# A change to a kernel

A Trainium2 kernel in raw Bass. Each change is traced through the code before it is run; then its result is given, and at the end why.

## The inputs

From the reference program:

~~~python
D_MODEL = 1024
BATCH = 1
SEQ = 1024
DEPTH = 2
DEC_BATCH = 8
DEC_SEQ = 1
PAST_LEN = 8192
PAGE_SIZE = 128
D_LRU = D_MODEL // 2
LRU_HEADS = 8
LRU_HD = D_LRU // LRU_HEADS
LRU_C = 8.0
CONV_W = 4
RET_HEADS = 4
RET_DK = D_MODEL // 16
RET_DV = 2 * RET_DK
D_RET = RET_HEADS * RET_DV
ROPE_BASE = 10000.0
SSD_HD = 64
D_SSD = D_MODEL // 2
SSD_HEADS = D_SSD // SSD_HD
SSD_GROUPS = 2
SSD_DSTATE = 128
SSD_CONV_DIM = D_SSD + 2 * SSD_GROUPS * SSD_DSTATE
D_MIX = D_LRU + D_RET + D_SSD
IN_SIZES = (D_LRU, D_LRU, RET_HEADS * RET_DK, RET_HEADS * RET_DK, D_RET, D_RET, D_SSD, SSD_CONV_DIM, SSD_HEADS)
D_IN = 2 * D_LRU + 2 * RET_HEADS * RET_DK + 2 * D_RET + D_SSD + SSD_CONV_DIM + SSD_HEADS
CHUNK = 128
D_FF = 128 * ((8 * D_MODEL // 3 + 127) // 128)
FFN_CONV_W = 3
EPS = 1e-6
kernel_name = 'hybrid_lru_retention_ssd_convffn_step'
~~~

The reference program's inputs, by name, type and shape:

~~~text
x_prompt: float32 [1, 1024, 1024]
x_sample: float32 [8, 1, 1024]
state_lru_conv: float32 [2, 8, 3, 512]
state_lru_h: float32 [2, 8, 512]
state_ret: float32 [2, 8, 4, 64, 128]
state_ssd_conv: float32 [2, 8, 3, 1024]
state_ssd: float32 [2, 8, 8, 64, 128]
state_ffn_conv: float32 [2, 8, 2, 2816]
norm_mix_g: float32 [2, 1024]
w_in: float32 [2, 1024, 4104]
lru_conv_w: float32 [2, 4, 512]
lru_conv_b: float32 [2, 512]
lru_wr: float32 [2, 8, 64, 64]
lru_br: float32 [2, 512]
lru_wi: float32 [2, 8, 64, 64]
lru_bi: float32 [2, 512]
lru_lambda: float32 [2, 512]
ret_norm_g: float32 [2, 4, 128]
ssd_conv_w: float32 [2, 4, 1024]
ssd_conv_b: float32 [2, 1024]
ssd_dt_bias: float32 [2, 8]
ssd_a_log: float32 [2, 8]
ssd_d: float32 [2, 8]
ssd_norm_g: float32 [2, 512]
w_out: float32 [2, 1536, 1024]
norm_ffn_g: float32 [2, 1024]
ffn_w_up: float32 [2, 1024, 5632]
ffn_conv_w: float32 [2, 3, 2816]
ffn_conv_b: float32 [2, 2816]
ffn_w_down: float32 [2, 2816, 1024]
norm_final_g: float32 [1024]
~~~

## The kernel

This version passes the check below. Parts that the changes do not touch are left out, as marked.

~~~python
from contextlib import ExitStack
import numpy as np
import concourse.bass as bass
from concourse import mybir
ALU = mybir.AluOpType
ACT = mybir.ActivationFunctionType
F32 = mybir.dt.float32
F32R = mybir.dt.float32r
AX_X = mybir.AxisListType.X
P = 128
D_MODEL, SEQ, DEPTH, DEC = 1024, 1024, 2, 8
PAST_LEN = 8192
T = SEQ + DEC
NG = 3
TG = T // NG
KD = D_MODEL // P
CHUNK = 128
NCH = SEQ // CHUNK
# ... lines 19 to 25 left out
EPS = 1e-6
# ... lines 27 to 32 left out
FIRST_ENTRIES, PER_BLOCK, LAST_ENTRIES = 8, 18, 22
# ... lines 34 to 91 left out
    for ms, points in zip(DURING, POINTS):
# ... lines 93 to 95 left out
        at, upto, done = {}, 0.0, 0.0
# ... lines 97 to 110 left out
        for point, _ in points:
# ... lines 112 to 119 left out
LOOPED = FB - 2
ENTRIES = FIRST_ENTRIES + PER_BLOCK * LOOPED + LAST_ENTRIES
PIECES = FIRST_ENTRIES + 22 * LOOPED + 26
DOWNS = KD * LOOPED + 12
# ... lines 124 to 129 left out
        self.nc, self.ctx, self.before = nc, ctx, before
        self.sems, self.count, self.at, self.delta = {}, {}, {}, {}
        self.loops, self.turns = [], {}
    def sem(self, kind):
        if kind not in self.sems:
            self.sems[kind] = self.ctx.enter_context(self.nc.semaphore(kind))
        return self.sems[kind]
    def on(self, kind, key=None, n=1):
        self.count[kind] = self.count.get(kind, 0) + n
        self.at[kind, key] = (self.count[kind], [x for x, _ in self.loops])
        return self.sem(kind), n
    def loop(self, name, turns, var):
        return _Loop(self, name, turns, var)
    def value(self, kind, key, last=False):
        src = self.before or self
        if (kind, key) not in src.at:
# ... lines 146 to 154 left out
    def after(self, kind, key=None):
        return self.sem(kind), self.value(kind, key)
class Line:
    def __init__(self, sg, kind):
        self.sg, self.kind, self.n = sg, kind, 0
    def step(self):
        self.n += 1
        return self.sg.on(self.kind, self.n)
    def last(self):
        return self.sg.after(self.kind, self.n)
def pick(tile, base, blk, stride, off, n=1):
    if isinstance(blk, int):
        at = base + blk * stride + off
# ... lines 168 to 185 left out
def build(nc, io, ctx, before):
    sg = Signals(nc, ctx, before)
    def sb(name, shape, dt=F32):
        return ctx.enter_context(nc.sbuf_tensor("sb_" + name, shape, dt))
    x = sb("x", [P, KD, T])
    w_raw = sb("w_raw", [P, 2, 1024])
    w_hi = sb("w_hi", [P, 2, 1024], F32R)
    w_lo = sb("w_lo", [P, 2, 1024], F32R)
# ... lines 194 to 197 left out
    rstd = sb("rstd", [P, T])
    raw = sb("raw", [P, 2, T + 3])
    par = sb("par", [P, NPAR])
    gains = sb("gains", [P, (2 * DEPTH + 1) * KD])
    ident = sb("ident", [P, P])[:]
    ones = sb("ones", [P, P])
    gf = sb("gf", [P, KD])
    small = sb("small", [P, 64])
    rt = sb("rt", [P, NCH + 1])
# ... lines 207 to 212 stand in the diff
        pt = mx("pt", [P, 6, T])
        h_hi = mx("h_hi", [P, KD, T], F32R)
        ch = mx("ch", [P, 3584])
        ev = mx("ev", [P, 2, T])
# ... lines 217 to 226 left out
    fpt = sb("fpt", [P, 2, T])
    rawx = sb("rawx", [P, 1024])
    wsum = sb("wsum", [P, 512])
    tab = sb("tab", [P, T])
    ps = ctx.enter_context(nc.psum_tensor("ps", [P, 8, 512], F32))
# ... lines 232 to 261 left out
    def g3(ap):
        return ap.rearrange("p (g n) -> p g n", g=NG)
# ... lines 264 to 268 left out
    M0 = 2
    LAST_IN = RING["in", INS[-1], NG - 1]
    def xt(u):
        return pt[:, 2:4, :] if u in (2, 4) else xt2[:]
    def values_ready(u):
        r = RING["in", TILE0[UNITS[u]] + 3, NG - 1]
        return sg.after(f"p_free{r % NB}", r)
    def Y(u):
        if u == 4:
            return h_hi[:, KD - 2:KD, :], h_lo[:, KD - 2:KD, :]
# ... lines 279 to 284 stand in the diff
        return ap.rearrange("p (g n) -> p g n", g=2)
    def pair_bank(b):
# ... lines 287 to 291 left out
    def w_place(t, e):
        r = e % 3
        return t[:, r // 2, 512 * (r % 2):512 * (r % 2) + 512]
# ... lines 295 to 300 left out
        sem, n = sg.sem(f"f_raw{f % 3}"), 16 * (f // 3 + 1)
# ... lines 302 to 308 left out
    def seen(kind, layer, b, n, ahead=0):
        per, first, step = STEPS[kind]
# ... lines 311 to 318 left out
    def d_freed(layer, b, n):
        if isinstance(b, int):
            return sg.sem("d_free"), layer * DOWNS + (b * KD + n + M0)
        return sg.sem("d_free"), layer * DOWNS + b * KD + (n + M0)
# ... lines 323 to 330 left out
    def h_cols(t, k, g):
        at = (I1 if k < 4 else I2) * 4 * H + (k % 4) * H
        if g == 0:
            return flat(t)[:, at:at + TG]
        if g == 2:
            return flat(t)[:, at + 4 * H + 2 * TG - H:at + 5 * H]
        step = 4 * H - TG
        return flat(t)[:, at + TG:at + TG + 2 * step].rearrange("p (a n) -> p a n", a=2)[:, :, 0:TG // 2]
    def h_row(t, k):
        i = I1 if k < 4 else I2
        return t[:, i:i + 2, k % 4, :]
    y2_hi = p_hi[:, I7].rearrange("p k n -> p (k n)").rearrange("p (j n) -> p j n", j=2)
# ... lines 343 to 351 stand in the diff
    block = ctx.enter_context(nc.Block())
    @block.sync
    def _(sp):
        def step():
            sp.sem_inc(sg.sem("sync_steps"), 1)
        sp.dma_start(w_raw[:, 0, :], io["w"][0]).then_inc(sg.sem("w_raw0"), 16)
        sp.dma_start(gains[:], io["gains"]).then_inc(*sg.on("gains_loaded", None, 16))
# ... lines 359 to 362 left out
        sp.dma_start(ident, io["con"][:, 0:P]).then_inc(*sg.on("ident_loaded", None, 16))
# ... lines 364 to 367 left out
        with sp.Fori(0, DEPTH) as layer, sg.loop("layer", DEPTH, layer):
# ... lines 369 to 374 left out
            def more(upto):
                while fill[0] < min(upto, MIXS):
                    weights(fill[0])
# ... lines 378 to 386 stand in the diff
                step()
                sp.dma_start(io["proj"][i], ev[:, EV[i], :]).then_inc(*sg.on(f"ev_stored{EV[i]}", i, 16))
# ... lines 389 to 614 left out
            sp.dma_start(w_raw[:, 1, :], io["w"][layer * SLOTS + (SLOTS + 1)]).then_inc(sg.sem("w_raw1"), 16)
            for j in range(2):
                sp.wait_ge(sg.sem(f"ffn_stored{j}"), layer * (16 * FB) + 16 * FB)
# ... lines 618 to 628 stand in the diff
        for kind in ("old_rows", "small_stored", "rows_stored", "ffn_stored0", "ffn_stored1", "y_stored0", "y_stored1"):
            sp.wait_ge(sg.sem(kind), (before or sg).count.get(kind, 16))
            step()
    @block.gpsimd
    def _(pool):
        pool.wait_ge(*sg.after("ones_ready"))
        pool.nop().then_inc(sg.sem("w_split_done"), FREE)
        def hi_of(o, a, cols):
            nc.gpsimd.tensor_tensor(o, a, ones[:, 0:1].to_broadcast([P, cols]), ALU.mult).then_inc(sg.sem("w_hi_done"), 1)
# ... lines 638 to 640 left out
        with pool.Fori(0, DEPTH) as layer, sg.loop("layer", DEPTH, layer):
            with pool.Fori(0, PAIRS - 1) as i, sg.loop("split", PAIRS - 1, i):
                for q in range(2):
# ... lines 644 to 647 left out
                    lo_of(w_lo[:, q, :], w_raw[:, q, :], w_hi[:, q, :]).then_inc(sg.sem("w_split_done"), 1)
            def lo(b, e, src):
                r = e if b is None else e + 2
                pool.wait_ge(*seen("f_hi", layer, b, e + 1))
                lo_of(w_place(w_lo, r), src, w_place(w_hi, r)).then_inc(sg.sem("f_lo"), 1)
            def los_done(b, e):
                pool.wait_ge(*seen("f_lo", layer, b, e))
            def sums_done(b, n):
# ... lines 656 to 693 left out
            def split_half(q, h, n):
# ... lines 695 to 697 left out
                return lo_of(w_lo[:, q, s], w_raw[:, q, s], w_hi[:, q, s])
# ... lines 699 to 701 left out
            pool.wait_ge(*seen("f_done", layer, LOOPED, turn(19)))
            split_half(0, 0, 2)
            pool.wait_ge(*seen("f_done", layer, LOOPED, turn(20)))
# ... lines 705 to 710 stand in the diff
        behind = []
        def weights_done():
            if behind:
                q, r = behind.pop()
                pe.wait_ge(*sg.after("p_ready", r))
                pe.nop().then_inc(sg.sem(f"w_used{q}"), 1)
        def three(o, wh, wl, ah, al, first, last):
            mm(o, wh, ah, start=first, stop=False)
            mm(o, wh, al, start=False, stop=False)
            return mm(o, wl, ah, start=False, stop=last)
# ... lines 721 to 724 left out
        def bank(r):
# ... lines 726 to 730 left out
        def in_piece(p):
            _, i, g = p
# ... lines 733 to 744 left out
        def out_piece(p):
            _, u, mo, g = p
# ... lines 747 to 753 left out
            yh, yl = Y(u)
# ... lines 755 to 761 left out
        def first_out_pieces(u, pieces):
# ... lines 763 to 766 left out
            yh, yl = Y(u)
# ... lines 768 to 782 left out
        def fin_piece(p):
            _, mo, g = p
# ... lines 785 to 789 left out
            for k in range(4):
                yh, yl = Y(4 + k // 2)
# ... lines 792 to 805 left out
        def token_sums(key, freed=None):
            for c in range(NCH + 1):
                s = slice(c * CHUNK, min((c + 1) * CHUNK, T))
                ins = mm(ps[0:s.stop - s.start, 7, c:c + 1], rstd[:, s], ones[:, 0:1], start=True, stop=True)
                if c == 0 and freed:
                    ins.then_inc(sg.sem(freed), 1)
            ins.then_inc(*sg.on("tok_sum", key))
# ... lines 813 to 873 left out
        def decode_s(u):
            for w in range(2):
                for h in range(4):
                    v = tok[0:8, w, 56 + 4 * u + h:57 + 4 * u + h].to_broadcast([8, 64])
                    c0, r0 = 256 + 16 * w + 8 * (h // 2), 64 * (h % 2)
# ... lines 879 to 929 left out
        def gates(u, j):
            pe.wait_ge(*sg.after("conv_done", (u, j)))
            for g in range(NG):
# ... lines 933 to 937 left out
                else:
                    pe.wait_ge(*sg.after("sig", (u - 1, 2 * NG + n - 2)))
# ... lines 940 to 947 left out
        for _ in range(20):
            mm(ps[:, 3, 0:128], ones[:], ones[:], start=True, stop=True)
        with pe.Fori(0, DEPTH) as layer, sg.loop("layer", DEPTH, layer):
            def tile_k(bank0, q, k, last):
                w = slice(k * P, (k + 1) * P)
                return three_wide(ps[:, bank0:bank0 + 3, :], w_hi[:, q, w], w_lo[:, q, w], h_hi[:, k, :], h_lo[:, k, :],
                                  k == 0, last)
            slot_ready(0)
            pe.wait_ge(sg.sem("d_free"), layer * DOWNS + (M0 - 1))
            for k in range(5):
                pe.wait_ge(sg.sem("h_split"), layer * KD + (k + 1))
                tile_k(4, 0, k, False)
            slot_ready(1)
# ... lines 961 to 979 stand in the diff
                for g, (c0, n) in enumerate(DT):
# ... lines 981 to 990 stand in the diff
            for c in range(NCH + 1):
                g, n = c // 3, min(CHUNK, T - c * CHUNK)
                q = slice(32 * g, 32 * g + 8)
                o = ps[0:n, 4 + g, 8 * (c % 3):8 * (c % 3) + 8]
                ins = mm(o, dtT[q, c % 3 * CHUNK:c % 3 * CHUNK + n], ident[q, 32 * g:32 * g + 8], start=True, stop=True)
# ... lines 996 to 998 left out
            for u in range(2):
                at = PLAN[u]
                if u == 1:
                    pe.wait_ge(*sg.after("da_ready"))
                    pe.wait_ge(*sg.after("sig", (0, 2 * NG - 1)))
                    mm(ps[:, 7, 128:192], C("causal", 0, 128), tok[:, 1, 0:64], start=True, stop=True)
                    mm(ps[:, 7, 192:256], ones[:], tok[:, 1, 0:64], start=True, stop=True).then_inc(*sg.on("cum_done"))
                run(at["pre"])
                if u == 1:
                    pe.wait_ge(*sg.after("cum_copied"))
                    mm(ps[0:64, 6, 0:128], tok[:, 2, 0:64], ident, start=True, stop=True).then_inc(*sg.on("cumT_done"))
# ... lines 1010 to 1034 left out
            def entry_ready(b, e):
                pe.wait_ge(*seen("f_lo", layer, b, e + 1))
            def product(b, bank0, e, panel):
                r = e + 2
                wh, wl = w_place(w_hi, r), w_place(w_lo, r)
# ... lines 1040 to 1046 left out
                ins.then_inc(sg.sem("f_done"), 1)
            def plain_tile(j):
# ... lines 1049 to 1051 left out
                for k in range(KD):
# ... lines 1053 to 1063 left out
                    if k % 4 == 3:
                        ins.then_inc(sg.sem("f_done"), 1)
                    if j == 1 and k == 3:
                        spread_rstd("ffn")
            def up_pair(b, pair):
# ... lines 1069 to 1073 left out
                else:
                    pe.wait_ge(*d_freed(layer, b, -1))
# ... lines 1076 to 1079 left out
                else:
                    pe.wait_ge(*seen("f_ev", layer, b, 0))
                    pe.wait_ge(*d_freed(layer, b, 0))
# ... lines 1083 to 1094 left out
            def down_piece(b, p, e, at, ys):
                if p < 2:
                    pe.wait_ge(*seen("f_ev", layer, b, 13 + p))
                else:
                    pe.wait_ge(*d_freed(layer, b, p - 1))
                wh, wl = w_place(w_hi, e + 2), w_place(w_lo, e + 2)
                n = 2 * len(ys)
                for k in range(n):
                    w = slice((at + k) * P, (at + k + 1) * P)
# ... lines 1104 to 1109 stand in the diff
                pe.wait_ge(*sg.after(f"p_free{b_}", last))
            token_sums("ffn")
            for j in range(1, 4):
                plain_tile(j)
            with pe.Fori(0, LOOPED) as b, sg.loop("ffn", LOOPED, b):
# ... lines 1115 to 1117 left out
                for p in range(KD):
                    if p % 2 == 0:
                        entry_ready(b, 14 + p // 2)
                    down_piece(b, p, 14 + p // 2, 2 * (p % 2), [Yf(False)])
# ... lines 1122 to 1124 left out
            for p in range(KD):
                if p == 4:
                    pe.wait_ge(*seen("f_split", layer, LOOPED, 2))
# ... lines 1128 to 1153 stand in the diff
        line = Line(sg, "act_line")
        def gain(m, g):
            return gains[:, g * KD + m:g * KD + m + 1] if isinstance(g, int) else gains[:, bass.ds(g * KD + m, 1)]
        def square(m, key):
            if m >= 2:
                act.wait_ge(*sg.after("sq_used", (key, m - 2)))
# ... lines 1160 to 1169 stand in the diff
            af(rt[:], rt[:], ACT.Sqrt).then_inc(*sg.on("tok_root", key))
        def root_table(u):
            af(small[:, 8 + u:9 + u], ones[:, 0:1], ACT.Sqrt)
        def y_free(u):
            if u == 4:
                act.wait_ge(*sg.after("p_ready", LAST_IN))
            elif u == 5:
                act.wait_ge(*sg.after("p_ready", RING["out", 3, KD - 1, NG - 1]))
            elif u > 0:
                act.wait_ge(*sg.after("p_ready", RING["out", u - 1, KD - 1, NG - 1]))
# ... lines 1180 to 1190 left out
        def tap_s(u, j):
# ... lines 1192 to 1196 left out
            af(tile, raw[:, j % 2, 3:T + 3], ACT.Identity, bias=A("ssd_b", t),
               scale=A("ssd_w", 4 * t + 3)).then_inc(*sg.on("tap", (u, j)))
        def tap_l(u, j):
            t = 2 * u + j
            act.wait_ge(*sg.after(f"raw_loaded{j}", (u, j)))
            af(pt[:, XC[u] + j, :], raw[:, j, 3:T + 3], ACT.Identity, bias=A("lru_b", t),
               scale=A("lru_w", 4 * t + 3)).then_inc(*sg.on("tap", (u, j)))
# ... lines 1204 to 1242 left out
        def widen_values(u):
            act.wait_ge(*sg.after("rope_done", u))
            act.wait_ge(*values_ready(u))
            for h in range(2):
                wide = raw[:, 1, 0:1024].rearrange("p (b h n) -> p b h n", b=DEC, h=2)[:, :, h, :]
# ... lines 1248 to 1257 left out
        def tail(u):
            act.wait_ge(*sg.after("sy_ready", u))
            if u < 4:
                act.wait_ge(*line.last())
                af(junk[0:8, :], ps[0:8, 6, 0:256], ACT.Square, accum_out=ss[0:8, 8:9]).then_inc(*sg.on("ss_done", u))
# ... lines 1263 to 1270 left out
            af(rr[:, 0:n], rr[:, 0:n], ACT.Sqrt).then_inc(*sg.on("rr_root", u))
# ... lines 1272 to 1275 left out
            yh, _ = Y(u)
# ... lines 1277 to 1282 left out
            for j in range(2):
                act.wait_ge(*sg.after("turned", (u, j)))
                af(yh[:, j, 0:SEQ].rearrange("p (a n) -> p a n", a=2), ps[:, 4 + 2 * j:6 + 2 * j, :], ACT.Identity,
                   scale=g[:, j:j + 1]).then_inc(*sg.on("y_hi", (u, j)))
# ... lines 1287 to 1295 left out
        af(rgc[:, 0, 0:1], ones[:, 0:1], ACT.Square)
        act.wait_ge(sg.sem("w_raw0"), 16)
        af(w_hi[:, 0, :], w_raw[:, 0, :], ACT.Identity).then_inc(*sg.on("first_hi", 0))
        act.wait_ge(*sg.after("gains_loaded"))
        for m in range(KD):
            if m == 5:
# ... lines 1302 to 1311 stand in the diff
            af(rgc[:, :, 1], rgc[:, :, 0], ACT.Exp, scale=-1.0).then_inc(*sg.on("lam_exp"))
# ... lines 1313 to 1323 stand in the diff
                q = slice(32 * g, 32 * g + 8)
                ins = af(dtT[q, 0:n], ps[q, 3, 0:n], ACT.Identity)
            ins.then_inc(*sg.on("dt_taken"))
            act.wait_ge(*sg.after("tok_spread", "mix"))
            af(rstd[:, 512:1024], ps[:, 3, :], ACT.Identity).then_inc(*sg.on("rstd_half"))
# ... lines 1329 to 1333 left out
            af(tok[:, 3, :], tok[:, 3, :], ACT.Exp, scale=-1.0).then_inc(*sg.on("dt_exp"))
            for u in range(2):
                if u == 1:
# ... lines 1337 to 1343 left out
                    af(tok[0:64, 3:5, 0:64], ps[0:64, 6, 0:128].rearrange("p (a n) -> p a n", a=2),
                       ACT.Identity).then_inc(*sg.on("cumT_ready"))
                    act.wait_ge(*sg.after("small_stored", (0, 1)))
                    act.wait_ge(*sg.after("y_split", 0))
                for j in range(2):
                    t = 2 * u + j
                    for g in range(NG):
# ... lines 1351 to 1354 left out
                        af(pt[:, 4 + j, gc(g)], ps[:, b0 + 1, 0:TG], ACT.Sigmoid,
                           bias=A("bi", t)).then_inc(*sg.on("sig", (u, n)))
# ... lines 1357 to 1359 left out
                act.wait_ge(*sg.after("sig", (u, 2 * NG - 1)))
                for j in range(2):
                    t = 2 * u + j
                    af((T0, T1)[j], pt[:, RG[u] + j, :], ACT.Tanh, scale=rgc[:, t, 3:4]).then_inc(*sg.on("tanh", (u, j)))
                    act.wait_ge(*sg.after("tanh", (u, j)))
                    af(pt[:, RG[u] + j, :], pt[:, RG[u] + j, :], ACT.Exp,
                       scale=rgc[:, t, 4:5]).then_inc(*sg.on("r_exp", (u, j)))
                    act.wait_ge(*sg.after("r_exp", (u, j)))
                    act.wait_ge(*sg.after("gated", (u, j)))
                    af(pt[:, XC[u] + j, :], pt[:, RG[u] + j, :], ACT.Square).then_inc(*sg.on("r_square", (u, j)))
# ... lines 1370 to 1428 left out
            def hi_row(m):
                af(h_row(p_hi, m), x[:, m, :].rearrange("p (a n) -> p a n", a=2), ACT.Identity,
                   scale=gf[:, m:m + 1]).then_inc(*sg.on("pn_hi", ("h", m)))
# ... lines 1432 to 1503 left out
            def tap(b, blk, tag, j):
                act.wait_ge(*seen("f_gate", layer, b, j + 1))
                wt = A_dyn(blk, j)
                af(fpt[:, j, :], raw[:, j, 2:T + 2], ACT.Identity, bias=wt[3],
                   scale=wt[2]).then_inc(*sg.on("ffn_tap", (tag, j)))
# ... lines 1509 to 1532 left out
            def next_block(b):
                for e in range(3):
                    hi(b, e, 1)
                act.wait_ge(*seen("f_done", layer, b, 0, 1))
# ... lines 1537 to 1554 left out
            act.wait_ge(*seen("f_done", layer, None, 1))
# ... lines 1556 to 1576 left out
            def next_tile(m):
                act.wait_ge(*d_freed(layer, LOOPED, 5 + m))
                refresh(m, layer * 2 + 2, "next")
            next_tile(0)
            hi(LOOPED, 19)
            next_tile(1)
            next_tile(2)
# ... lines 1584 to 1592 stand in the diff
        line = Line(sg, "dve_line")
        stt = v.scalar_tensor_tensor
        def add_square(m, key):
            dve.wait_ge(*sg.after("sq_tile", (key, m)))
            if m == 0:
                v.tensor_copy(rstd[:], ev[:, 0, :]).then_inc(*sg.on("sq_used", (key, 0)))
# ... lines 1599 to 1604 stand in the diff
        def part(m, g, key):
            dve.wait_ge(*sg.after("h_hi", (key, m)))
            gp = gains[:, bass.ds(g * KD + m, 1)] if not isinstance(g, int) else gains[:, g * KD + m:g * KD + m + 1]
            stt(h_lo[:, m, :], x[:, m, :], gp, h_hi[:, m, :].bitcast(F32),
                ALU.mult, ALU.subtract).then_inc(sg.sem("h_split"), 1)
        def token_norm(key, sums):
            dve.wait_ge(*sg.after("tok_sum", key))
            v.tensor_scalar(rt[:, 0:NCH], sums[:, 0:NCH], 1.0 / D_MODEL, EPS, ALU.mult, ALU.add)
            v.tensor_scalar(rt[0:DEC, NCH:NCH + 1], sums[0:DEC, NCH:NCH + 1], 1.0 / D_MODEL, EPS, ALU.mult,
                            ALU.add).then_inc(*sg.on("tok_ms", key))
            dve.wait_ge(*sg.after("tok_root", key))
            v.reciprocal(rt[:], rt[:]).then_inc(*sg.on("tok_rstd", key))
        def take_rstd():
            dve.wait_ge(*sg.after("tok_spread", "mix"))
            v.tensor_copy(rstd[:, 0:512], ps[:, 7, :])
            dve.wait_ge(*sg.after("rstd_half"))
            v.tensor_copy(rstd[:, SEQ:T], ps[:, 4, 400:408]).then_inc(*sg.on("rstd_ready", "mix"))
            dve.wait_ge(*sg.after("rstd_ready", "mix"))
        def evict(p):
# ... lines 1624 to 1626 left out
            if p[0] == "in":
                _, i, g = p
# ... lines 1629 to 1637 left out
                v.tensor_tensor(into, o, rstd[:, gc(g)], ALU.mult).then_inc(*sg.on(f"p_free{r % NB}", r))
            else:
                mo, g = p[-2:]
                v.tensor_tensor(x[:, mo, gc(g)], o, x[:, mo, gc(g)], ALU.add).then_inc(*sg.on(f"p_free{r % NB}", r))
# ... lines 1642 to 1671 left out
        def rope_cos(u, j):
# ... lines 1673 to 1679 left out
            stt(raw[:, j, 0:T], raw[:, j, 0:T], sc, T1, ALU.mult, ALU.mult)
        def rope_sin(u, j):
            sc = 1.0 if j == 0 else RET_DK ** -0.5
            stt(pt[:, j, :], pt[:, j, :], sc, T0, ALU.mult, ALU.mult).then_inc(*line.step())
        def rope_sum(u, j):
            dve.wait_ge(*line.last())
            ins = v.tensor_tensor(pt[:, j, :], pt[:, j, :], raw[:, j, 0:T], ALU.add)
# ... lines 1687 to 1694 stand in the diff
            rope_sum(u, j)
        def masked_queries(u):
            v.memset(qm, 0.0).then_inc(*line.step())
            dve.wait_ge(*line.last())
            for h in range(2):
                q = slice(64 * h, 64 * h + 64)
# ... lines 1701 to 1833 left out
        def tail(u):
# ... lines 1835 to 1844 left out
            v.tensor_scalar(rr[:, 0:n], ss[:, 0:n], 1.0 / w, EPS, ALU.mult, ALU.add).then_inc(*sg.on("rr_ms", u))
            dve.wait_ge(*sg.after("rr_root", u))
            v.reciprocal(rr[:, 0:n], rr[:, 0:n]).then_inc(*line.step())
# ... lines 1848 to 1852 left out
            for j in range(2):
# ... lines 1854 to 1858 left out
                v.tensor_tensor(o, o, ro.unsqueeze(2).to_broadcast([P, NCH, 128]), ALU.mult).then_inc(*sg.on("scaled", (u, j)))
# ... lines 1860 to 1864 left out
            yh, yl = Y(u)
# ... lines 1866 to 1884 left out
            if u == 4:
                pre = PLAN[5]["pre"]
                run(pre[:2])
                rope_sin(5, 1)
                run(pre[2:4])
# ... lines 1890 to 1895 stand in the diff
        v.nop().then_inc(sg.sem("d_free"), M0)
        v.nop().then_inc(sg.sem("par_free"), FREE)
        def first_lo(q):
# ... lines 1899 to 1902 left out
            v.tensor_tensor(w_lo[:, q, :], w_raw[:, q, :], w_hi[:, q, :].bitcast(F32),
                            ALU.subtract).then_inc(sg.sem("w_split_done"), 1)
        first_lo(0)
        dve.wait_ge(*sg.after("gains_loaded"))
        for m in range(KD):
# ... lines 1908 to 1921 stand in the diff
                                 gains[:, bass.ds(layer * (2 * KD), KD)].unsqueeze(2).to_broadcast([P, KD, SSD_H]),
                                 ALU.mult).then_inc(*sg.on("wdt_ready"))
            for kind, tiles in (("ssd", 8), ("lru", 4)):
                pv = A(kind + "_prev", 0, 24 * tiles).rearrange("p (t k b) -> p t k b", t=tiles, k=3)
                w = A(kind + "_w", 0, 4 * tiles).rearrange("p (t f) -> p t f", f=4)[:, :, 0:3]
                v.tensor_tensor(pv, pv, w.unsqueeze(3).to_broadcast([P, tiles, 3, DEC]), ALU.mult).then_inc(*line.step())
# ... lines 1928 to 1930 left out
            def log1p(e, s, s2, p):
                v.tensor_scalar(s, e, 2.0, None, ALU.add).then_inc(*line.step())
                dve.wait_ge(*line.last())
                v.reciprocal(s, s).then_inc(*line.step())
# ... lines 1935 to 1941 left out
                for n in (15, 13, 11, 9, 7, 5, 3):
                    stt(p, p, 1.0 / n, s2, ALU.add, ALU.mult).then_inc(*line.step())
                    dve.wait_ge(*line.last())
                stt(p, p, 1.0, s, ALU.add, ALU.mult).then_inc(*line.step())
# ... lines 1946 to 1954 left out
            v.tensor_scalar(rgc[:, :, 3], rgc[:, :, 2], 8.0, None, ALU.mult).then_inc(*line.step())
            dve.wait_ge(*line.last())
# ... lines 1957 to 1966 stand in the diff
            dve.wait_ge(*line.last())
            bias = A("dt_bias", 0, 8)
            for g in range(NG):
                n = 3 if g < 2 else 2
                o = tok[:, 2, 24 * g:24 * g + 8 * n].rearrange("p (c h) -> p c h", h=8)
                ins = v.tensor_tensor(o, ps[:, 4 + g, 0:8 * n].rearrange("p (c h) -> p c h", h=8),
                                      rt[:, 3 * g:3 * g + n].unsqueeze(2).to_broadcast([P, n, 8]), ALU.mult)
# ... lines 1974 to 1977 left out
            v.tensor_tensor(o, o, bias.unsqueeze(1).to_broadcast([P, 8, 8]), ALU.add).then_inc(*sg.on("dt_in"))
# ... lines 1979 to 1985 left out
            stt(tok[:, 1, :].rearrange("p (c h) -> p c h", h=8), tok[:, 0, :].rearrange("p (c h) -> p c h", h=8),
                     -1.0, small[:, 0:8].unsqueeze(1).to_broadcast([P, 9, 8]), ALU.mult, ALU.mult).then_inc(*sg.on("da_ready"))
# ... lines 1988 to 1990 left out
            for u in range(2):
# ... lines 1992 to 2010 left out
                for j in range(2):
                    dve.wait_ge(*sg.after("sig", (u, NG * j + NG - 1)))
# ... lines 2013 to 2098 left out
            def gp(m):
# ... lines 2100 to 2157 left out
            def piece_done(b, n, ahead=0):
                dve.wait_ge(*seen("f_done", layer, b, n, ahead))
# ... lines 2160 to 2244 left out
            def down(b, p, mo):
                piece_done(b, 15 + p)
                v.tensor_tensor(g3(x[:, mo, :]), down_bank(p)[:, :, 0:TG], g3(x[:, mo, :]),
                                ALU.add).then_inc(sg.sem("d_free"), 1)
# ... lines 2249 to 2251 left out
            v.tensor_copy(rstd[:, SEQ:T], ps[:, 4, 400:408]).then_inc(*sg.on("rstd_ready", "ffn"))
# ... lines 2253 to 2294 left out
            y_rest(LOOPED, 0, y2_hi, y2_lo, 0).then_inc(sg.sem("f_split"), 1)
            y_rest(LOOPED, 0, y2_hi, y2_lo, 1).then_inc(sg.sem("f_split"), 1)
            for p in range(2, 4):
# ... lines 2298 to 2332 stand in the diff
    log_g = np.log1p(-np.exp2(-5.0 - np.arange(RET_H, dtype=f8)))
    i = np.arange(CHUNK, dtype=f8)
# ... lines 2335 to 2448 left out
    d["gains"] = np.concatenate(g + [tiles(i["norm_final_g"])], axis=1)
# ... lines 2450 to 2478 left out
        at = np.argsort(order)
# ... lines 2480 to 2498 left out
    io = {k: nc.dram_tensor(k, a.shape, F32, kind="ExternalInput").ap() for k, a in arrays.items()}
    for k, shape in OUTS.items():
        io[k] = nc.dram_tensor(k, shape, F32, kind="ExternalOutput").ap()
# ... lines 2502 to 2509 left out
    before = program(bacc.Bacc("TRN2", target_bir_lowering=False, num_devices=1, dynamic_dma_scratch_size=1024), arrays, None)
# ... lines 2511 to 2514 left out
~~~

## The check

Each version is built for the chip and then run in the instruction-level simulator with its race detector on. The run must end, and the outputs must be finite and agree with the reference within bounds. A version can fail by a data race, a semaphore race, a deadlock, NaN or inf, wrong values, a read of memory that it has not written, or a refusal by the build. The simulator fills memory that was never written with NaN and refuses most reads of bytes that still belong to an earlier tile.

## Change 1, to the kernel above

~~~diff
--- before.py
+++ after.py
@@ -207,6 +207,7 @@
     ss = sb("ss", [P, 2 * NCH + 2])
     rr = sb("rr", [P, 2 * NCH + 2])
     rgc = sb("rgc", [P, 4, 6])
+    eps = sb("eps", [P, 2])
     with ExitStack() as mixer:
         def mx(name, shape, dt=F32):
             return mixer.enter_context(nc.sbuf_tensor("sb_" + name, shape, dt))
@@ -279,6 +280,12 @@
         return y_hi[:], y_lo[:]
     DT = [(0, 384), (384, 384), (768, T - 768)]
     dtT = ch[:, 3072:3456]
+    LAST_CHUNKS = [(0, 128, 256), (384, 512, 640), (768, 896, T - CHUNK)]
+    POOL_TILES = [(5, 6), (5, 6), (5,)]
+    def tg(g):
+        return slice(DT[g][0], DT[g][0] + DT[g][1])
+    def sums_ready(layer):
+        return sg.sem("sums_part"), layer * NG + NG
     n0, n1 = slice(0, H), slice(H, T)
     ta, tb = tab[:, n0], tab[:, n1]
     def g2(ap):
@@ -343,9 +350,9 @@
     y2_lo = p_lo[:, I7].rearrange("p k n -> p (k n)").rearrange("p (j n) -> p j n", j=2)
     P1_BANK, P5_BANK, P2_BANK, P6_BANK = (6, 4), (4, 6), 2, 0
     def out_tile(m):
-        return ev[:, m, :] if m < 2 else pt[:, m - 2, :]
-    def parts(m):
-        return [slice(0, 512), slice(512, T)] if m in (0, KD - 1) else [slice(0, T)]
+        return fpt[:, m - 5, :] if m in (5, 6) else raw[:, 0, 0:T] if m == 7 else pt[:, m, :]
+    def y_tiles(g):
+        return [m for m in range(KD) if m not in POOL_TILES[g]]
     fourths = [panel4[:, k, :] for k in range(4)]
     def Yf(last):
         return (y2_hi, y2_lo) if last else (y_hi[:], y_lo[:])
@@ -378,9 +385,9 @@
                     fill[0] += 1
             def spill(i):
                 if i == 24:
-                    sp.wait_ge(*sg.after("t0_scaled"))
+                    sp.wait_ge(*sg.after("tile_scaled", 0))
                 elif i == 25:
-                    sp.wait_ge(*sg.after("t1_scaled"))
+                    sp.wait_ge(*sg.after("tile_scaled", 1))
                 else:
                     last = RING["in", i, NG - 1]
                     sp.wait_ge(*sg.after(f"p_free{last % NB}", last))
@@ -618,11 +625,11 @@
                 step()
         for name in ("lru", "ssd", "ffn"):
             sp.dma_start(io[f"o_{name}_old"], io[f"i_{name}_old"]).then_inc(*sg.on("old_rows", None, 16))
-        for m in range(KD):
-            for n, s in enumerate(parts(m)):
-                sp.wait_ge(*sg.after("y_ready", (m, n)))
+        for g in range(NG):
+            for m in y_tiles(g):
+                sp.wait_ge(*sg.after("y_ready", (m, g)))
                 step()
-                sp.dma_start(io["y"][m][:, s], out_tile(m)[:, s]).then_inc(*sg.on(f"y_stored{m % 2}", (m, n), 16))
+                sp.dma_start(io["y"][m][:, tg(g)], out_tile(m)[:, tg(g)]).then_inc(*sg.on("y_stored0", (m, g), 16))
         for q in range(2):
             sp.wait_ge(sg.sem(f"w_raw{q}"), 16 * (DEPTH * PAIRS + 1))
             step()
@@ -705,6 +712,12 @@
             split_half(0, 1, 3).then_inc(sg.sem("w_split_done"), 1)
             pool.wait_ge(*seen("f_done", layer, LOOPED, turn(21)))
             split_half(1, 0, 4).then_inc(sg.sem("w_split_done"), 1)
+        for g in range(NG):
+            pool.wait_ge(*sg.after("rstd_half", ("last", g)))
+            for m in POOL_TILES[g]:
+                pool.wait_ge(*sg.after("rstd_half", ("y", m)))
+                nc.gpsimd.tensor_tensor(out_tile(m)[:, tg(g)], out_tile(m)[:, tg(g)], tab[:, tg(g)],
+                                        ALU.mult).then_inc(*sg.on("y_pool", (m, g)))
     @block.tensor
     def _(pe):
         mm = nc.tensor.matmul
@@ -961,19 +974,21 @@
             pe.wait_ge(sg.sem("d_free"), layer * DOWNS + M0)
             for k in range(5):
                 tile_k(0, 1, k, False)
+            pe.wait_ge(sg.sem("h_split"), layer * KD + 6)
+            tile_k(0, 1, 5, False)
             for k in range(5, KD):
                 pe.wait_ge(sg.sem("h_split"), layer * KD + (k + 1))
                 ins = tile_k(4, 0, k, k == KD - 1)
-            ins.then_inc(*sg.on("t0_ready"))
-            for k in range(5, KD):
+            ins.then_inc(*sg.on("tile_ready", 0))
+            for k in range(6, KD):
                 ins = tile_k(0, 1, k, k == KD - 1)
-                if k == 5:
+                if k == 6:
                     ins.then_inc(sg.sem("w_used0"), 1)
-            ins.then_inc(*sg.on("t1_ready"))
+            ins.then_inc(*sg.on("tile_ready", 1))
             pe.wait_ge(*sg.after("ident_loaded"))
             pe.wait_ge(*sg.after("const_loaded"))
             pe.wait_ge(*sg.after("ones_ready"))
-            pe.wait_ge(*sg.after("sums_done"))
+            pe.wait_ge(*sums_ready(layer))
             token_sums("mix", "w_used1")
             pe.wait_ge(*sg.after("wdt_ready"))
             for k in range(KD):
@@ -981,10 +996,10 @@
                     ins = mm(ps[32 * g:32 * g + 8, 3, 0:n], A("wdt", 8 * k, 8), x[:, k, c0:c0 + n],
                              start=k == 0, stop=k == KD - 1)
             ins.then_inc(*sg.on("dt_done"))
-            pe.wait_ge(*sg.after("t1_free"))
+            pe.wait_ge(*sg.after("tile_free", 1))
             run([("in", 26, 0)])
             pe.wait_ge(*sg.after("dt_taken"))
-            pe.wait_ge(*sg.after("t0_free"))
+            pe.wait_ge(*sg.after("tile_free", 0))
             spread_rstd("mix")
             run([("in", 26, 1)])
             pe.wait_ge(*sg.after("rstd_ready", "mix"))
@@ -1104,6 +1119,18 @@
                     yh, yl = ys[k // 2]
                     ins = three_wide(down_bank(p), wh[:, w], wl[:, w], yh[:, k % 2, :], yl[:, k % 2, :], k == 0, k == n - 1)
                 ins.then_inc(sg.sem("f_done"), 1)
+            def last_piece():
+                wh, wl = w_place(w_hi, 23), w_place(w_lo, 23)
+                for g in range(NG):
+                    for k in range(4):
+                        w = slice(k * P, (k + 1) * P)
+                        yh, yl = Yf(k >= 2)
+                        ins = three(ps[:, g, 0:DT[g][1]], wh[:, w], wl[:, w], yh[:, k % 2, tg(g)], yl[:, k % 2, tg(g)],
+                                    k == 0, k == 3)
+                    if g < NG - 1:
+                        ins.then_inc(*sg.on("last_part", g))
+                    else:
+                        ins.then_inc(sg.sem("f_done"), 1)
             plain_tile(0)
             for b_ in range(NB):
                 last = max(r for r in RING.values() if r % NB == b_)
@@ -1128,26 +1155,30 @@
                 if p % 2 == 0:
                     entry_ready(LOOPED, 14 + p // 2)
                 down_piece(LOOPED, p, 14 + p // 2, 2 * (p % 2), [Yf(p >= 4)])
-            for p in range(KD, 12):
+            for p in range(KD, 11):
                 entry_ready(LOOPED, 10 + p)
                 down_piece(LOOPED, p, 10 + p, 0, [Yf(False), Yf(True)])
-        pe.wait_ge(*sg.after("sq_used", ("next", KD - 2)))
-        token_sums("most")
-        pe.wait_ge(*sg.after("sq_tile", ("next", KD - 1)))
-        for c in range(NCH + 1):
-            s = slice(c * CHUNK, min((c + 1) * CHUNK, T))
-            ins = mm(ps[0:s.stop - s.start, 3, c:c + 1], ev[:, 1, s], ones[:, 0:1], start=True, stop=True)
-        ins.then_inc(*sg.on("tok_sum", "last"))
-        pe.wait_ge(sg.sem("d_free"), DEPTH * DOWNS + M0)
-        for _ in range(4):
-            mm(ps[:, 4, 0:128], ones[:], ones[:], start=True, stop=True)
-        pe.wait_ge(*sg.after("tok_rstd", "last"))
-        for c in range(NCH + 1):
-            n = min(CHUNK, T - c * CHUNK)
-            o = ps[:, c // 4, (c % 4) * CHUNK:(c % 4) * CHUNK + n]
-            ins = nc.tensor.transpose(o, rt[0:n, c:c + 1].to_broadcast([n, P]), ident[0:n, 0:n])
-            if c in (3, NCH):
-                ins.then_inc(*sg.on("spread", c // 4 - c // NCH))
+            entry_ready(LOOPED, 21)
+            pe.wait_ge(*d_freed(layer, LOOPED, 10))
+            last_piece()
+        def last_sums(g):
+            pe.wait_ge(*sg.after("sums_part", ("next", g)))
+            for n, c0 in enumerate(LAST_CHUNKS[g]):
+                ins = mm(ps[:, 7, NG * g + n:NG * g + n + 1], rstd[:, c0:c0 + CHUNK], ones[:, 0:1], start=True, stop=True)
+            ins.then_inc(*sg.on("tok_sum", ("last", g)))
+        def last_spread(g):
+            pe.wait_ge(*sg.after("tok_rstd", ("last", g)))
+            for n, c0 in enumerate(LAST_CHUNKS[g]):
+                at = c0 - DT[g][0]
+                ins = nc.tensor.transpose(ps[:, g, at:at + CHUNK], rt[:, NG * g + n:NG * g + n + 1].to_broadcast([P, P]),
+                                          ident)
+            ins.then_inc(*sg.on("spread", g))
+        last_sums(0)
+        last_sums(1)
+        last_spread(0)
+        last_sums(2)
+        last_spread(1)
+        last_spread(2)
     @block.scalar
     def _(act):
         af = nc.scalar.activation
@@ -1160,10 +1191,12 @@
             af(ev[:, m % 2, :], x[:, m, :], ACT.Square).then_inc(*sg.on("sq_tile", (key, m)))
         def part(m, g, key):
             af(h_hi[:, m, :], x[:, m, :], ACT.Identity, scale=gain(m, g)).then_inc(*sg.on("h_hi", (key, m)))
+        def last_square(g, key):
+            if g == 0:
+                act.wait_ge(*sg.after("sq_used", (key, KD - 3)))
+            af(ev[:, 1, tg(g)], x[:, KD - 1, tg(g)], ACT.Square).then_inc(*sg.on("sq_tile", (key, "last", g)))
         def refresh(m, g, key):
             square(m, key)
-            if m == KD - 2:
-                act.wait_ge(sg.sem("f_done"), layer * PIECES + PIECES)
             part(m, g, key)
         def root(key):
             act.wait_ge(*sg.after("tok_ms", key))
@@ -1302,10 +1335,15 @@
                 act.wait_ge(sg.sem("w_raw1"), 16)
                 af(w_hi[:, 1, :], w_raw[:, 1, :], ACT.Identity).then_inc(*sg.on("first_hi", 1))
             act.wait_ge(*sg.after(f"x_loaded{m}"))
-            part(m, 0, "start")
-        for m in range(KD):
+            if m < KD - 2:
+                part(m, 0, "start")
+        for m in range(KD - 1):
             square(m, "start")
+        for g in range(NG):
+            last_square(g, "start")
         with act.Fori(0, DEPTH) as layer, sg.loop("layer", DEPTH, layer):
+            for m in (KD - 2, KD - 1):
+                part(m, layer * 2, "top")
             act.wait_ge(*sg.after("par_loaded"))
             af(rgc[:, :, 0], A("lam", 0, 4), ACT.Abs).then_inc(*line.step())
             act.wait_ge(*line.last())
@@ -1313,11 +1351,11 @@
             af(small[:, 0:8], A("a_log", 0, 8), ACT.Exp).then_inc(*sg.on("a_exp"))
             af(gf[:], gains[:, bass.ds((layer * 2 + 1) * KD, KD)], ACT.Identity).then_inc(*sg.on("gf_ready"))
             act.wait_ge(sg.sem("h_split"), layer * KD + KD)
-            act.wait_ge(*sg.after("sums_done"))
-            act.wait_ge(*sg.after("t0_ready"))
-            af(g3(ev[:, 0, :]), ps[:, 4:7, 0:TG], ACT.Identity).then_inc(*sg.on("t0_free"))
-            act.wait_ge(*sg.after("t1_ready"))
-            af(g3(ev[:, 1, :]), ps[:, 0:3, 0:TG], ACT.Identity).then_inc(*sg.on("t1_free"))
+            act.wait_ge(*sums_ready(layer))
+            act.wait_ge(*sg.after("tile_ready", 0))
+            af(g3(ev[:, 0, :]), ps[:, 4:7, 0:TG], ACT.Identity).then_inc(*sg.on("tile_free", 0))
+            act.wait_ge(*sg.after("tile_ready", 1))
+            af(g3(ev[:, 1, :]), ps[:, 0:3, 0:TG], ACT.Identity).then_inc(*sg.on("tile_free", 1))
             root("mix")
             act.wait_ge(*sg.after("dt_done"))
             for g, (_, n) in enumerate(DT):
@@ -1584,9 +1622,35 @@
             hi(LOOPED, 20)
             next_tile(3)
             hi(LOOPED, 21)
-            for m in range(4, KD):
+            for m in (4, 5):
                 next_tile(m)
-        root("last")
+            act.wait_ge(*d_freed(layer, LOOPED, 5 + KD - 2))
+            square(KD - 2, "next")
+            af(eps[:, 1:2], ones[:, 0:1], ACT.Sqrt)
+            for g in range(NG):
+                act.wait_ge(*(sg.after("sq_used", ("x", g)) if g < NG - 1 else d_freed(layer, LOOPED, 5 + KD - 1)))
+                last_square(g, "next")
+        def copy_rstd(g):
+            act.wait_ge(*sg.after("spread", g))
+            af(tab[:, tg(g)], ps[:, g, 0:DT[g][1]], ACT.Identity).then_inc(*sg.on("rstd_half", ("last", g)))
+        def last_root(g):
+            act.wait_ge(*sg.after("tok_sum", ("last", g)))
+            af(rt[:, NG * g:NG * g + NG], ps[:, 7, NG * g:NG * g + NG], ACT.Sqrt, scale=1.0 / D_MODEL,
+               bias=eps[:, 0:1]).then_inc(*sg.on("tok_root", ("last", g)))
+        def store_pool(g):
+            for m in POOL_TILES[g]:
+                act.wait_ge(*sg.after("y_pool", (m, g)))
+                act.dma_start(io["y"][m][:, tg(g)], out_tile(m)[:, tg(g)]).then_inc(*sg.on("y_stored1", (m, g), 16))
+        for m in (5, 6):
+            af(out_tile(m), x[:, m, :], ACT.Identity, scale=gain(m, 2 * DEPTH)).then_inc(*sg.on("rstd_half", ("y", m)))
+        last_root(0)
+        last_root(1)
+        copy_rstd(0)
+        last_root(2)
+        copy_rstd(1)
+        copy_rstd(2)
+        for g in range(NG):
+            store_pool(g)
     @block.vector
     def _(dve):
         v = nc.vector
@@ -1599,6 +1663,11 @@
             else:
                 dve.wait_ge(*sg.after("sq_used", (key, m - 1)))
                 v.tensor_tensor(rstd[:], rstd[:], ev[:, m % 2, :], ALU.add).then_inc(*sg.on("sq_used", (key, m)))
+        def last_add(g, key):
+            dve.wait_ge(*sg.after("sq_tile", (key, "last", g)))
+            if g == 0:
+                dve.wait_ge(*sg.after("sq_used", (key, KD - 2)))
+            v.tensor_tensor(rstd[:, tg(g)], rstd[:, tg(g)], ev[:, 1, tg(g)], ALU.add).then_inc(*sg.on("sums_part", (key, g)))
         def refresh(m, g, key):
             add_square(m, key)
             part(m, g, key)
@@ -1687,8 +1756,6 @@
             if (u, j) in ((4, 1), (5, 0)):
                 ins.then_inc(*sg.on("rope_done", u))
                 dve.wait_ge(*sg.after("rope_done", u))
-            else:
-                ins.then_inc(*sg.on("rope_half", u))
         def rope(u, j):
             rope_cos(u, j)
             rope_sin(u, j)
@@ -1890,6 +1957,7 @@
                 rope_sum(5, 1)
         v.memset(rt[:], 1.0)
         v.memset(ss[:], 1.0)
+        v.memset(eps[:], EPS)
         v.memset(rr[:], 1.0).then_inc(*line.step())
         v.memset(ones[:], 1.0).then_inc(*sg.on("ones_ready"))
         dve.wait_ge(*line.last())
@@ -1908,14 +1976,15 @@
             if m == 5:
                 first_lo(1)
             dve.wait_ge(*sg.after(f"x_loaded{m}"))
-            part(m, 0, "start")
+            if m < KD - 2:
+                part(m, 0, "start")
         for m in range(KD - 1):
             add_square(m, "start")
+        for g in range(NG):
+            last_add(g, "start")
         with dve.Fori(0, DEPTH) as layer, sg.loop("layer", DEPTH, layer):
-            dve.wait_ge(sg.sem("sq_tile"), layer * KD + KD)
-            dve.wait_ge(sg.sem("sq_used"), layer * KD + (KD - 1))
-            v.tensor_tensor(rstd[:], rstd[:], ev[:, 1, :], ALU.add).then_inc(*sg.on("sums_done"))
-            v.nop().then_inc(*sg.on("sq_used", "mix"))
+            for m in (KD - 2, KD - 1):
+                part(m, layer * 2, "top")
             dve.wait_ge(*sg.after("par_loaded"))
             v.tensor_tensor(A("wdt", 0, 64).rearrange("p (k h) -> p k h", h=SSD_H),
                                  A("wdt", 0, 64).rearrange("p (k h) -> p k h", h=SSD_H),
@@ -1957,10 +2026,10 @@
             v.tensor_scalar(rgc[:, :, 4], rgc[:, :, 2], -8.0, None, ALU.mult).then_inc(*sg.on("lam_ready"))
             token_norm("mix", ps[:, 7, 0:NCH + 1])
             take_rstd()
-            dve.wait_ge(*sg.after("t0_free"))
-            v.tensor_tensor(ev[:, 0, :], ev[:, 0, :], rstd[:], ALU.mult).then_inc(*sg.on("t0_scaled"))
-            dve.wait_ge(*sg.after("t1_free"))
-            v.tensor_tensor(ev[:, 1, :], ev[:, 1, :], rstd[:], ALU.mult).then_inc(*sg.on("t1_scaled"))
+            dve.wait_ge(*sg.after("tile_free", 0))
+            v.tensor_tensor(ev[:, 0, :], ev[:, 0, :], rstd[:], ALU.mult).then_inc(*sg.on("tile_scaled", 0))
+            dve.wait_ge(*sg.after("tile_free", 1))
+            v.tensor_tensor(ev[:, 1, :], ev[:, 1, :], rstd[:], ALU.mult).then_inc(*sg.on("tile_scaled", 1))
             run(in_tile(26))
             dve.wait_ge(*sg.after("dt_turned"))
             v.memset(tok[:, 2, :], 0.0).then_inc(*line.step())
@@ -2298,35 +2367,42 @@
                 down(LOOPED, p, p)
             dve.wait_ge(*seen("f_split", layer, LOOPED, 2))
             v.nop().then_inc(*sg.on("par_free"))
-            for mo in range(KD):
+            for mo in range(KD - 1):
                 if mo < 4:
                     dve.wait_ge(*d_freed(layer, LOOPED, mo + 1))
-                if mo == KD - 1:
-                    add_square(mo - 1, "next")
                 down(LOOPED, 4 + mo, mo)
-                if mo == KD - 1:
-                    part(mo - 1, layer * 2 + 2, "next")
-                elif mo >= 1:
+                if mo >= 1:
                     refresh(mo - 1, layer * 2 + 2, "next")
-            part(KD - 1, layer * 2 + 2, "next")
-        dve.wait_ge(*sg.after("tok_sum", "most"))
-        v.tensor_scalar(rt[:, 0:NCH], ps[:, 7, 0:NCH], 1.0 / D_MODEL, EPS, ALU.mult, ALU.add)
-        v.tensor_scalar(rt[0:DEC, NCH:NCH + 1], ps[0:DEC, 7, NCH:NCH + 1], 1.0 / D_MODEL, EPS, ALU.mult,
-                        ALU.add).then_inc(*line.step())
-        dve.wait_ge(*line.last())
-        dve.wait_ge(*sg.after("tok_sum", "last"))
-        stt(rt[:, 0:NCH], ps[:, 3, 0:NCH], 1.0 / D_MODEL, rt[:, 0:NCH], ALU.mult, ALU.add)
-        stt(rt[0:DEC, NCH:NCH + 1], ps[0:DEC, 3, NCH:NCH + 1], 1.0 / D_MODEL, rt[0:DEC, NCH:NCH + 1], ALU.mult,
-            ALU.add).then_inc(*sg.on("tok_ms", "last"))
-        dve.wait_ge(*sg.after("tok_root", "last"))
-        v.reciprocal(rt[:], rt[:]).then_inc(*sg.on("tok_rstd", "last"))
-        wide = ps[:, 0:3, :].rearrange("p a n -> p (a n)")
-        for m in range(KD):
-            gp = gains[:, 2 * DEPTH * KD + m:2 * DEPTH * KD + m + 1]
-            for n, s in enumerate(parts(m)):
-                if m == 0:
-                    dve.wait_ge(*sg.after("spread", n))
-                stt(out_tile(m)[:, s], x[:, m, s], gp, wide[:, s], ALU.mult, ALU.mult).then_inc(*sg.on("y_ready", (m, n)))
+            add_square(KD - 2, "next")
+            for g in range(NG):
+                if g < NG - 1:
+                    dve.wait_ge(*sg.after("last_part", g))
+                else:
+                    piece_done(LOOPED, 15 + 11)
+                xg = x[:, KD - 1, tg(g)]
+                ins = v.tensor_tensor(xg, ps[:, g, 0:DT[g][1]], xg, ALU.add)
+                if g < NG - 1:
+                    ins.then_inc(*sg.on("sq_used", ("x", g)))
+                else:
+                    ins.then_inc(sg.sem("d_free"), 1)
+                last_add(g, "next")
+        def last_rstd(g):
+            dve.wait_ge(*sg.after("tok_root", ("last", g)))
+            v.reciprocal(rt[:, NG * g:NG * g + NG], rt[:, NG * g:NG * g + NG]).then_inc(*sg.on("tok_rstd", ("last", g)))
+        def scale_out(g, ms):
+            for m in ms:
+                gp = gains[:, 2 * DEPTH * KD + m:2 * DEPTH * KD + m + 1]
+                stt(out_tile(m)[:, tg(g)], x[:, m, tg(g)], gp, ps[:, g, 0:DT[g][1]], ALU.mult,
+                    ALU.mult).then_inc(*sg.on("y_ready", (m, g)))
+        last_rstd(0)
+        last_rstd(1)
+        dve.wait_ge(*sg.after("spread", 0))
+        scale_out(0, y_tiles(0)[:2])
+        last_rstd(2)
+        scale_out(0, y_tiles(0)[2:])
+        for g in (1, 2):
+            dve.wait_ge(*sg.after("spread", g))
+            scale_out(g, y_tiles(g))
     return sg
 def constants():
     f8 = np.float64
~~~

### Trace

1. The hunks, in order.
   - `eps` [P,2] is added to SBUF.
   - `LAST_CHUNKS`, `POOL_TILES`, `tg` and `sums_ready` are new.
   - `out_tile` moves to pt 0..4, fpt 0..1 and raw[:,0].
   - SP: spill waits are renamed, and y is stored per third g.
   - GpSimd: new products of fpt with tab.
   - PE: k=5 of tile 1 moves earlier, `last_piece` writes banks 0..2, and the final sums go to bank 7 and the transposes to banks 0..2.
   - ACT: parts 6 and 7 move to the layer top, and the last square runs in thirds. The tail gains sqrt, copies to tab and DMA stores.
   - DVE: `sums_part` replaces `sums_done`, `rope_half` goes, and there is a new tail.

2. h_split count. The start now gives 6 increments, each layer top 2, each layer end 6. After the top of layer L the count is 6+2+8L = 8(L+1). PE waits `layer * KD + (k + 1)`, at most 8(L+1). The extra wait, `layer * KD + 6`, is met by the start or by `refresh(5)`. Closed.

3. Are top writes to h_hi[6..7] early, since the removed ACT wait on f_done guarded them? The last `last_square` waits `d_freed(layer, LOOPED, 5 + KD - 1)`, that is, all 12 downs. DVE gives that twelfth d_free only after `piece_done(LOOPED, 15 + 11)`. So ACT reaches the next top with f_done complete; that line closes it.

4. sums_part. Start gives 3, each layer 3. `sums_ready(layer)` is 3, then 6. The final waits are 7, 8, 9. sq_used per layer is seven adds plus ("x",0) and ("x",1), all from DVE in program order. `last_square(0)` waits on sq_used of m=5 for ev[1], and `last_add(0)` on m=6. No cycle: DVE adds x for third g before ACT squares it, and ACT squares before DVE adds the sum. Closed.

5. `last_piece`. DT widths are 384, 384 and 264, each inside one 512-column bank. `w_place(..., 23)` equals the old e+2 with e=21. PE's next layer opens banks 4..6 at M0-1 and 0..2 at M0, so the twelfth piece belonged on 0..2. The wait `d_freed(layer, LOOPED, 10)` frees pieces 0..9. f_done gets one increment and d_free one, matching PIECES and DOWNS. DVE reads bank g while PE writes g+1. Closed.

6. Final chunks. Third g=2 uses 768, 896 and 904. Columns 896..1023 and 904..1031 overlap, so the transposes rewrite equal rstd values at bank columns 136..255. The old transposes also overwrote bank data left by the down product, so rewriting does not add. rt columns 0..8 fit [P,9]. Each sum writes all 128 partitions, so no unwritten bytes are read.

7. eps. The memset precedes ones_ready on DVE. ACT writes only column 1 afterwards and reads column 0 as bias. Sqrt of sum/1024 + EPS equals the old formula. `scale` is immediate and `bias` a [P,1] SBUF pointer. Legal.

8. GpSimd. It reads fpt and tab only, no PSUM. `rstd_half` increments come only from ACT: one per layer, then ("y",5), ("y",6), then the thirds. Tile 6 in third 2 is written by ACT and later by DVE. DVE waits on spread 2, which follows tok_rstd 2 and tok_root 2, the latter after ACT's copy. Ordered. y_stored0 totals 6+6+7 = 19 DMAs, and SP's waits follow DVE's order. Closed.

9. Does raw[:,0] still feed a store? The `ffn_stored` DMAs probably read it, but their lines are left out, as are the waits of the last FFN block. SP waits on them, yet DVE's printed tail does not. Left as possible.

10. Bank 7. PE writes `ps[:, 7, NG * g + n:NG * g + n + 1]` for all three thirds. ACT reads `ps[:, 7, NG * g:NG * g + NG]` in `last_root(g)`. What orders PE's write for third 1 against ACT's read for third 0? PE waits only on sums_part 1, and ACT waits only on tok_sum 0. Third 2: PE passes `last_spread(0)`, which waits on tok_rstd 0, and sums_part 2. Neither covers `last_root(1)`, which ACT starts straight after `last_root(0)`. So the write of columns 6..8 and the read of columns 3..5 are unordered. They are disjoint bytes, but one bank and all four quadrants. The Trainium skill's PSUM page says two engines on one bank × quadrant at once collide even at disjoint columns, and that the guard must be by bank, not address.

11. Correction on likely timing for third 1. ACT first runs the third square, gated by d_free after `last_add(1)`, then two 1032-column copies, so PE's three small sums probably finish earlier. That is likely rather than enforced. For third 2 the margin is the reciprocal and three transposes against one small ACT read: also short and unenforced.

12. Banks 0..2. After `spread` g, ACT runs `af(tab[:, tg(g)], ps[:, g, 0:DT[g][1]], ...)`, while DVE runs `scale_out`, reading the same `ps[:, g, 0:DT[g][1]]`. Both wait on the same spread semaphore and neither waits for the other. DVE has six 384-column reads of bank 0, and ACT has one in the same span. An overlap is all but certain. The PSUM page counts ACT reads against DVE reads of one bank × quadrant as a collision too.

13. The kernel before the change kept such pairs apart. The closing sums used banks 7 and 3 separately, and PE waited for `t0_free` before `spread_rstd`, whose tail column range 400..407 of bank 4 does not overlap the 0..343 being copied. That makes the new sharing a departure.

14. Weighing. Counts, values, shapes and waits of the moved work close. What remains is unordered sharing of a PSUM bank: bank g between ACT and DVE on nearly every schedule, bank 7 between PE writes and ACT reads on some, then the possible raw store. Whether the detector counts disjoint columns or read against read is not visible, so passing stays quite possible. The forecast is a bank conflict in the tail.

Verdict before the run: it fails with a data race (chance of passing: 45 in 100).

### Result

The version failed with a data race.

~~~text
PsumBankConflict: PSUM bank conflict (core 0): Activation READ(ps) and the earlier PE WRITE(ps) both use PSUM bank 7, partitions 0-31, and nothing orders them: the earlier instruction is PE instruction #18082 and engine Activation is only synchronized with PE instructions through #18079.
Prior Instruction I-8650 :  PE Matmult out=[dt.float32@ps_set+3589:[[4096, 128], [1, 1]]] in=[dt.float32@sb_ones_set:[[128, 128], [1, 1]], dt.float32@sb_rstd_set+640:[[1032, 128], [1, 128]]] start_tensor_calc=True stop_tensor_calc=True tile_size=(128, 128) tile_position=(0, 0)  update:S[tok_sum]++1
Current Instruction I-10222 : ACT Activation wait:S[tok_sum]>=5 out=[dt.float32@sb_rt_set:[[9, 128], [1, 3]]] in=[dt.float32@ps_set+3584:[[4096, 128], [1, 3]], dt.float32@sb_eps_set:[[2, 128], [1, 1]], 0.0009765625, 0] func=ActivationFunctionType.Sqrt  update:S[tok_root]++1
~~~

## Trying a fix

Step 10 found this: PE #18082 writes column 5 (`ps_set+3589`) of bank 7 for third 1, while ACT, synchronized through #18079, reads columns 0 to 2 for third 0. Each third needs its own sums bank; step 12's ACT and DVE sharing of bank g needs ordering too.

~~~diff
--- before.py
+++ after.py
@@ -283,4 +283,5 @@
     LAST_CHUNKS = [(0, 128, 256), (384, 512, 640), (768, 896, T - CHUNK)]
     POOL_TILES = [(5, 6), (5, 6), (5,)]
+    SUM_BANKS = (7, 3, 4)
     def tg(g):
         return slice(DT[g][0], DT[g][0] + DT[g][1])
@@ -1165,5 +1166,6 @@
             pe.wait_ge(*sg.after("sums_part", ("next", g)))
             for n, c0 in enumerate(LAST_CHUNKS[g]):
-                ins = mm(ps[:, 7, NG * g + n:NG * g + n + 1], rstd[:, c0:c0 + CHUNK], ones[:, 0:1], start=True, stop=True)
+                ins = mm(ps[:, SUM_BANKS[g], NG * g + n:NG * g + n + 1], rstd[:, c0:c0 + CHUNK], ones[:, 0:1],
+                         start=True, stop=True)
             ins.then_inc(*sg.on("tok_sum", ("last", g)))
         def last_spread(g):
@@ -1636,5 +1638,5 @@
         def last_root(g):
             act.wait_ge(*sg.after("tok_sum", ("last", g)))
-            af(rt[:, NG * g:NG * g + NG], ps[:, 7, NG * g:NG * g + NG], ACT.Sqrt, scale=1.0 / D_MODEL,
+            af(rt[:, NG * g:NG * g + NG], ps[:, SUM_BANKS[g], NG * g:NG * g + NG], ACT.Sqrt, scale=1.0 / D_MODEL,
                bias=eps[:, 0:1]).then_inc(*sg.on("tok_root", ("last", g)))
         def store_pool(g):
@@ -2397,10 +2399,10 @@
         last_rstd(0)
         last_rstd(1)
-        dve.wait_ge(*sg.after("spread", 0))
+        dve.wait_ge(*sg.after("rstd_half", ("last", 0)))
         scale_out(0, y_tiles(0)[:2])
         last_rstd(2)
         scale_out(0, y_tiles(0)[2:])
         for g in (1, 2):
-            dve.wait_ge(*sg.after("spread", g))
+            dve.wait_ge(*sg.after("rstd_half", ("last", g)))
             scale_out(g, y_tiles(g))
     return sg
~~~

Sums use banks 7, 3 and 4, so no PE write meets ACT's root read. The eleventh down product is consumed by DVE before `sums_part`, which frees bank 4. DVE scales bank g only after ACT's copy. The new waits form no cycle: `copy_rstd(0)` precedes `last_root(2)`, and `last_rstd(2)` precedes the wait for third 1. The risks are earlier use of bank 3 in left-out lines and step 9's store from `raw`. Chance of passing: 82 in 100.

The patched version passed the check.

The check passed with both edits in, so no fault that it reports remains; the version was not run on a chip. The three sums banks cure the reported conflict. The try asks for more than is needed in saying that each third needs its own bank: before the sums of third 2, PE passes `last_spread(0)`, whose wait on `tok_rstd` 0 follows `last_root(0)`, so those sums could share bank 7 with third 0. The two `rstd_half` waits order the reads of bank g that step 12 named, but no run tested them alone. They give up the overlap of ACT's copy with DVE's `scale_out` on that bank. In the other order, `copy_rstd(0)` could wait only for `y_ready` of tiles 0 and 1: DVE scales the rest of third 0 after `last_rstd(2)`, which waits for `last_root(2)`, queued behind that copy, so a wait for a later tile would deadlock.

## Why change 1 failed

The rule is that two engines using one PSUM bank and the same partitions must be ordered, even at disjoint columns. The Trainium skill's PSUM page states it by bank × quadrant. In the kernel before the change, ACT's root read `rt`, not PSUM, and the closing sums that DVE read lay in banks 7 and 3.

On a chip, that page gives a collision error and wrong data when the two accesses coincide. Whether they would coincide here was not run.

The trace in hindsight. Step 10 decided it: it named the bank, the write of third 1 and the read of third 0.

Step 12 is false in part: "DVE has six 384-column reads of bank 0, and ACT has one in the same span". Only the two in `scale_out(0, y_tiles(0)[:2])` are unordered. The other four follow `last_rstd(2)`, which waits for `last_root(2)`, queued on ACT behind `copy_rstd(0)`.

Step 14 ranked bank g first, but the message reports bank 7.

The result settles that disjoint columns count. ACT's read against DVE's read was not reported, and the patched version orders the two, so the runs do not show whether the check would refuse it. Step 9 rested on left-out lines; the patched version keeps that `raw` tile and passed.

To carry over. When a reduction is split into parts so that PE fills a later part while another engine reads an earlier one, check by PSUM bank and quadrant, not by column: either the parts lie in different banks or quadrants, or waits order each write against each read.
